# A change to a kernel

A Trainium2 kernel in raw Bass. Each change is traced through the code before it is run; then its result is given, and at the end why.

## The inputs

From the reference program:

~~~python
D_MODEL = 1024
BATCH = 1
SEQ = 512
DEPTH = 2
N_META = 16
EPS = 1e-6
D_RNN = D_MODEL
RNN_BLOCKS = 4
RNN_BLOCK = D_RNN // RNN_BLOCKS
RNN_CONV = 4
LRU_C = 8.0
D_SC = D_MODEL
SC_CONV = 3
MLA_HEADS = 8
QK_NOPE = 128
QK_ROPE = 64
QK_HEAD = QK_NOPE + QK_ROPE
V_HEAD = 128
Q_LORA = 384
KV_LORA = 256
D_ATT = MLA_HEADS * V_HEAD
ROPE_THETA = 10000.0
Q_BLOCK = 128
N_BRANCH = 3
IN_SPLITS = (D_RNN, D_RNN, D_SC, D_SC, D_SC, D_SC, Q_LORA, KV_LORA, QK_ROPE, D_ATT, N_BRANCH * D_MODEL)
N_IN = sum(IN_SPLITS)
kernel_name = "hybrid_rglru_shortconv_mla_gated"
_drawn_inputs = setup_inputs
def setup_inputs(seed: int = 0) -> dict:
    key = jax.random.key(seed)
    ks = jax.random.split(key, 32)
    def nrm(k, shape, scale):
        return jax.random.normal(k, shape, jnp.float32) * scale
    def gain(k, shape):
        return 1.0 + 0.05 * jax.random.normal(k, shape, jnp.float32)
    a8 = jax.random.uniform(ks[10], (DEPTH, D_RNN), jnp.float32, 0.9, 0.999)
    a_base = a8 ** (1.0 / LRU_C)
    rg_lambda = jnp.log(a_base) - jnp.log1p(-a_base)
    return {
        "x": nrm(ks[0], (BATCH, SEQ, D_MODEL), 1.0),
        "meta": nrm(ks[1], (N_META, D_MODEL), 1.0),
        "norm_g": gain(ks[2], (DEPTH, D_MODEL)),
        "w_in": nrm(ks[3], (DEPTH, D_MODEL, N_IN), D_MODEL ** -0.5),
        "rg_conv_w": nrm(ks[4], (DEPTH, RNN_CONV, D_RNN), RNN_CONV ** -0.5),
        "rg_conv_b": nrm(ks[5], (DEPTH, D_RNN), 0.02),
        "rg_wa": nrm(ks[6], (DEPTH, RNN_BLOCKS, RNN_BLOCK, RNN_BLOCK), RNN_BLOCK ** -0.5),
        "rg_ba": nrm(ks[7], (DEPTH, D_RNN), 0.02),
        "rg_wx": nrm(ks[8], (DEPTH, RNN_BLOCKS, RNN_BLOCK, RNN_BLOCK), RNN_BLOCK ** -0.5),
        "rg_bx": nrm(ks[9], (DEPTH, D_RNN), 0.02),
        "rg_lambda": rg_lambda,
        "rg_out": nrm(ks[11], (DEPTH, D_RNN, D_MODEL), D_RNN ** -0.5),
        "sc_conv_w": nrm(ks[12], (DEPTH, SC_CONV, D_SC), SC_CONV ** -0.5),
        "sc_out": nrm(ks[13], (DEPTH, D_SC, D_MODEL), D_SC ** -0.5),
        "mla_cq_g": gain(ks[14], (DEPTH, Q_LORA)),
        "mla_w_uq": nrm(ks[15], (DEPTH, Q_LORA, MLA_HEADS * QK_HEAD), Q_LORA ** -0.5),
        "mla_ckv_g": gain(ks[16], (DEPTH, KV_LORA)),
        "mla_w_uk": nrm(ks[17], (DEPTH, KV_LORA, MLA_HEADS * QK_NOPE), KV_LORA ** -0.5),
        "mla_w_uv": nrm(ks[18], (DEPTH, KV_LORA, MLA_HEADS * V_HEAD), KV_LORA ** -0.5),
        "mla_qnorm_g": gain(ks[19], (DEPTH, QK_HEAD)),
        "mla_knorm_g": gain(ks[20], (DEPTH, QK_HEAD)),
        "mla_out": nrm(ks[21], (DEPTH, D_ATT, D_MODEL), D_ATT ** -0.5),
        "gate_b": nrm(ks[22], (DEPTH, N_BRANCH, D_MODEL), 0.02),
        "w_out": nrm(ks[23], (DEPTH, D_MODEL, D_MODEL), D_MODEL ** -0.5),
    }
def setup_inputs(seed=0):
    import zlib
    import numpy as np
    out = dict(_drawn_inputs(seed))
    spreads = {}
    factors = {'rg_ba': 28.105,
     'rg_bx': 8.0,
     'mla_cq_g': 8.0,
     'mla_ckv_g': 8.0,
     'mla_qnorm_g': 8.0,
     'mla_knorm_g': 8.0,
     'gate_b': 8.0}
    for name, (base, spread) in spreads.items():
        noise = np.random.default_rng([zlib.crc32(name.encode()), seed]).standard_normal(out[name].shape)
        drawn = base * np.exp(spread * noise) if base else spread * noise
        out[name] = __import__('jax').numpy.asarray(drawn.astype(out[name].dtype))
    for name, factor in factors.items():
        out[name] = (out[name] * factor).astype(out[name].dtype)
    return out
~~~

## The kernel

This version passes the check below. Parts that the changes do not touch are left out, as marked.

~~~python
from contextlib import ExitStack
import numpy as np
import concourse.bass as bass
from concourse import mybir
F32 = mybir.dt.float32
F32R = mybir.dt.float32r
ALU = mybir.AluOpType
ACT = mybir.ActivationFunctionType
AX = mybir.AxisListType
P = 128
DEPTH = 2
D = 1024
KT = D // P
META = 16
T = 512 + META
HALF = T // 2
HEADS = 8
PAIRS = HEADS // 2
NOPE, ROPE, VHEAD = 128, 64, 128
QLAT, KVLAT = 384, 256
KQ, KV = QLAT // P, KVLAT // P
QK = NOPE + ROPE
EPS = 1e-6
SCALE = QK ** -0.5
# ... lines 25 to 27 left out
TOK = 106
NTOK = -(-T // TOK)
# ... lines 30 to 38 left out
LO_PIECES = 4
X_CHUNKS = 4
(NORM_G, CW0, CW1, CW2, CW3, CB, BA, BX, LAM, SW0, SW1, SW2, GB0, GB1, GB2) = range(15)
NPARAM = 15
# ... lines 43 to 49 stand in the diff
    "NORM": [("stat", 3, "norm_mm"), ("spread", 3, "norm_mm")],
    "CQ": [("kv0", 0, "unit_used"), ("kv1", 1, "unit_used"), ("q0", 2, "unit_used"), ("kr", 0, "unit_used"),
# ... lines 52 to 58 stand in the diff
            ("g1", 0, "unit_used"), ("b1", 1, "unit_used"), ("ga1", 0, "unit_used"), ("av1", 1, "att_mm")],
    "RG": [("x0", 0, "unit_used"), ("x1", 1, "unit_used"), ("g0", 2, "unit_used"), ("g1", 3, "unit_used"),
           ("a0", 0, "rg_mm"), ("a1", 1, "rg_mm"), ("i0", 2, "rg_mm"), ("i1", 3, "rg_mm"),
           ("mg0", 0, "unit_used"), ("mg1", 1, "unit_used"), ("my0", 2, "unit_used"), ("my1", 3, "unit_used")],
    "OUT": [],
}
for _s in ("MR", "MS"):
    TILES[_s] = [("g0", 0, "unit_used"), ("g1", 1, "unit_used"), ("y0", 2, "unit_used"), ("y1", 3, "unit_used")]
SIGNALS = {
    "x_ready": ("NORM", 8), "x_squared": ("NORM", 8), "x_summed": ("NORM", 7), "norm_mm": ("NORM", 2),
    "xg_hi": ("NORM", 8), "xg_lo": ("NORM", 8), "n_rms": ("NORM", 1), "n_diag": ("NORM", 5), "x_floor": ("NORM", 1),
    "rinv": ("NORM", 1), "h_full": ("NORM", 8), "h_hi": ("NORM", 8), "h_lo": ("NORM", 8),
    "cq_mm": ("CQ", 4), "kv_summed": ("CQ", 1), "q_lat_summed": ("CQ", 1), "kr_sum": ("CQ", 1), "kr_normed": ("CQ", 1), "kv_ms": ("CQ", 1),
    "kv_rms": ("CQ", 1), "kv_rinv": ("CQ", 1), "kv_diag": ("CQ", 5), "lat_squared": ("CQ", 5), "kr_sq": ("CQ", 1),
# ... lines 73 to 79 stand in the diff
    "gatt_tanh": ("ATT", 2), "scores": ("ATT", 10), "row_max": ("ATT", 10), "row_bias": ("ATT", 10),
    "probs": ("ATT", 10), "row_rinv": ("ATT", 10), "probs_scaled": ("ATT", 10), "turned": ("ATT", 10),
    "turned_hi": ("ATT", 10), "turned_lo": ("ATT", 10), "att_hi": ("ATT", 2), "att_lo": ("ATT", 2),
    "lam_abs": ("NORM", 1), "lam_exp": ("NORM", 1), "merged_R": ("MR", 2), "scb_hi": ("MR", 2), "scb_lo": ("MR", 2), "merged_S": ("MS", 2), "merged_hi": ("MS", 2), "merged_lo": ("MS", 2),
# ... lines 84 to 90 left out
AHEAD = {"unit_used": RING, "unit_split": STAGING, "rope_split": 1, "ab_split": 1, "rg_mm": 1, "att_mm": 1,
# ... lines 92 to 94 left out
    before = sum(of(s) for s in names[:names.index(stage)])
    return before, sum(of(s) for s in names)
# ... lines 97 to 100 left out
def build(nc, xt, w_units, w_pair, params, hparams, consts, rope, stream):
    with ExitStack() as ctx:
        def sb(name, shape, dt=F32, scope=ctx):
            return scope.enter_context(nc.sbuf_tensor(name, shape, dt))
        sems = {}
        def sem(name):
            if name not in sems:
                sems[name] = ctx.enter_context(nc.semaphore(name))
            return sems[name]
        def at(name, l, i, k):
            stage, per = SIGNALS[name]
            return sem(name), l * (STAGES[stage][0] * per) + i * per + (k + AHEAD.get(name, 0))
        def ready(stage, l, i, tile):
            names = [t[0] for t in TILES[stage]]
            n = names.index(tile)
            signal = TILES[stage][n][2]
            k = sum(t[2] == signal for t in TILES[stage][:n + 1])
            if signal == "unit_used":
                return sem(signal), unit_value(stage, l, i, k) + RING
            return at(signal, l, i, k)
        def slot_of(stage, tile):
            return next(t[1] for t in TILES[stage] if t[0] == tile)
        def slot_free(stage, l, i, tile):
            names = [t[0] for t in TILES[stage]]
            n, s = (0, tile) if isinstance(tile, int) else (names.index(tile), slot_of(stage, tile))
# ... lines 126 to 129 left out
        def freed(stage, tile):
            return sem(f"slot_free{slot_of(stage, tile)}")
        def was_read(stage, l, i, tile):
            s, before = slot_free(stage, l, i, tile)
            return s, before + 1
# ... lines 135 to 144 left out
        pv = sb("channel_params", [P, DEPTH * NPARAM * KT])
        hp = sb("head_params", [P, DEPTH * NHPARAM])
        decay_neg = sb("decay_neg", [P, DEPTH * KT])
# ... lines 148 to 153 stand in the diff
        token = sb("token", [P, 16])
        ident_r, causal_r = sb("ident_r", [TOK, TOK], F32R), sb("causal_r", [TOK, TOK], F32R)
        spare = [sb(f"spare{n}", [P, T]) for n in range(2)]
# ... lines 157 to 163 left out
        with ExitStack() as att:
# ... lines 165 to 167 left out
            qn_hi, qn_lo = a("qn_hi", [P, 2, T]), a("qn_lo", [P, 2, T])
            kn_hi, kn_lo = a("kn_hi", [P, 2, T]), a("kn_lo", [P, 2, T])
            qr_both = a("qr_hi_and_lo", [P, 2, T])
            kr_hi, kr_lo = a("kr_hi", [P, 2, T]), a("kr_lo", [P, 2, T])
            v_hi, v_lo = a("v_hi", [TOK, NTOK, 2 * VHEAD]), a("v_lo", [TOK, NTOK, 2 * VHEAD])
# ... lines 173 to 176 left out
            with ExitStack() as early:
                ct = [sb(f"early{n}", [P, T], F32, early) for n in range(8)]
        SCONV = 3
        with ExitStack() as tail:
            sb("att_hole", [P, 83264 // 4], F32, tail)
            s_c, s_g, s_acc = (sb(name, [P, T], F32, tail) for name in ("sc_c", "sc_gate", "sc_acc"))
            s_pad = sb("sc_pad", [P, T + SCONV - 1], F32, tail)
# ... lines 184 to 215 left out
        ps = ctx.enter_context(nc.psum_tensor("slots", [P, 4, 2, 512], F32))
# ... lines 217 to 219 left out
        def slot(s):
            return ps[:, s, :, 0:HALF]
        def halves(ap):
            return ap.rearrange("p (a b) -> p a b", a=2)
# ... lines 224 to 231 left out
        def hparam(l, which):
            return hp[:, bass.ds(l * NHPARAM + which, 1)]
# ... lines 234 to 320 left out
                pool.wait_ge(sem("unit_used"), unit_value(stage, l, i, j) + 1)
# ... lines 322 to 357 left out
                            sem("q_summed"), 1)
# ... lines 359 to 374 left out
        def _(pe):
# ... lines 376 to 394 left out
            def free(stage, l, i, name):
                pe.wait_ge(*slot_free(stage, l, i, name))
                return ps[:, slot_of(stage, name)]
            def tiles(buf):
                return lambda k: buf[:, k, :]
            def dense(stage, l, i, name, j, x_hi, x_lo, tile_there=None, kept_only=False, ks=range(KT)):
# ... lines 401 to 403 left out
                for k in ks:
# ... lines 405 to 410 left out
                    mm = product(out, hi, lo, tiles(x_hi), tiles(x_lo), KT, range(k, k + 1), kept_only)
                turns, per, left = STAGES[stage]
                if ks[-1] == KT - 1:
                    mm.then_inc(sem("unit_used"), 1 + left * (j == per - 1))
            def token_sums(out, groups):
                for g_, t in [(g_, t) for g_ in range(len(groups)) for t in range(NTOK)]:
                    t0, nt_ = TOKS[t]
                    mm = pe.matmul(out[0:nt_, g_, t:t + 1], groups[g_][:, t0:t0 + nt_], ones[0:groups[g_].shape[0], 0:1],
                                   start=True, stop=True)
                return mm
            def spread(out, diag, tile_there):
                pe.wait_ge(*tile_there(NTOK - 1))
                for a_ in range(2):
                    mm = pe.matmul(out[:, a_, 0:HALF], ones[0:TOK, :], diag[0:TOK, a_ * HALF:(a_ + 1) * HALF],
                                   start=True, stop=True)
                return mm
            def spread_sum(out, squares):
                for a_ in range(2):
                    mm = pe.matmul(out[:, a_, 0:HALF], ones[0:squares.shape[0], :],
                                   squares[:, a_ * HALF:(a_ + 1) * HALF], start=True, stop=True)
                return mm
            def scores(l, p, h, i):
# ... lines 433 to 435 left out
                for bank, k0, k1 in chunks:
# ... lines 437 to 440 left out
                    for m, (q, k) in enumerate(parts):
                        mm = pe.matmul(bank[:, 0:k1 - k0], q[:, q0:q0 + nq], k[:, k0:k1], start=(m == 0),
                                       stop=(m == 4 and not masked))
                    if masked:
                        mm = pe.matmul(bank[:, q0 - k0:keys - k0], ident_r[0:nq, 0:nq],
                                       causal_r[0:nq, 0:nq], start=False, stop=True)
                mm.then_inc(sem("scores"), 1)
            def turn(l, p, h, i):
# ... lines 449 to 453 left out
                for j in range(i + 1):
                    k0, nk = TOKS[j]
                    bank, col = (0, j * TOK) if j < 4 else (1, 0)
                    mm = pe.transpose(ps[0:nk, 3, bank, col:col + nq], probs[0:nq, k0:k0 + nk],
                                      ident[0:nq, 0:nq])
                mm.then_inc(sem("turned"), 1)
            def attend(l, p, h):
                out = free("ATT", l, p, f"av{h}")
                pe.wait_ge(*at("turned_lo", l, p, 5 * h + 5))
                for j, (k0, nk) in enumerate(TOKS):
                    for a_ in range(2):
# ... lines 465 to 468 left out
                        for n, (v, pt) in enumerate(((v_hi, pt_hi), (v_hi, pt_lo), (v_lo, pt_hi))):
                            mm = pe.matmul(out[:, a_, q0 - a_ * HALF:q1 - a_ * HALF],
# ... lines 471 to 473 left out
                mm.then_inc(sem("att_mm"), 1)
            for l in range(DEPTH):
                def latent(name, j, ks=range(KT)):
                    if l > 0 and j < 3:
                        pe.wait_ge(sem("x_ready"), l * KT + (KT // 2 + slot_of("CQ", name) + 1))
# ... lines 479 to 484 left out
                out = free("NORM", l, 0, "stat")
# ... lines 486 to 488 left out
                out = free("NORM", l, 0, "spread")
                spread(out, n_diag, lambda t: at("n_diag", l, 0, t + 1)).then_inc(sem("norm_mm"), 1)
                latent("kr", 3)
                out = free("CQ", l, 0, "stat_kv")
# ... lines 493 to 495 left out
                out = free("CQ", l, 0, "spread_kv")
                spread(out, n_diag, lambda t: at("kv_diag", l, 0, t + 1)).then_inc(sem("cq_mm"), 1)
                latent("q2", 5)
                out = free("CQ", l, 0, "sum_kr")
                spread_sum(out, kr_sq[0:ROPE]).then_inc(sem("cq_mm"), 1)
                out = free("CQ", l, 0, "stat_q")
                pe.wait_ge(*at("q_lat_summed", l, 0, 1))
                pe.wait_ge(*at("lat_squared", l, 0, KV + 3))
                for t0, nt_ in TOKS:
                    t = t0 // TOK
                    for n, squares in enumerate((q_lat_sq[0], q_lat_sq[2])):
                        mm = pe.matmul(out[0:nt_, 0, t:t + 1], squares[:, t0:t0 + nt_], ones[:, 0:1],
                                       start=(n == 0), stop=(n == 1))
# ... lines 509 to 515 stand in the diff
                    def values(name, toks):
                        out = free("ATT", l, p, name)
                        pe.wait_ge(*at("probs" if name == "va" else "turned_lo", l, p, 0))
                        for t in toks:
                            t0, nt_ = TOKS[t]
                            for k in range(KV):
                                cols = slice((4 + 2 * k) * P, (6 + 2 * k) * P)
                                for n, (x, w) in enumerate(((kv_hi, w_hi), (kv_hi, w_lo), (kv_lo, w_hi))):
                                    mm = pe.matmul(out[0:nt_, t % 4 // 2, (t % 2) * 256:(t % 2) * 256 + 256],
                                                   x[:, k, t0:t0 + nt_], w[0][:, cols],
                                                   start=(k == 0 and n == 0), stop=(k == KV - 1 and n == 2))
                        return mm
                    values("va", range(4)).then_inc(sem("att_mm"), 1)
                    for h in range(2):
                        out = free("ATT", l, p, f"kn{h}")
# ... lines 531 to 546 stand in the diff
                            tiles(cq_hi), tiles(cq_lo), KQ).then_inc(sem("att_mm"), 1)
                    filled = [0]
                    def fill(ks):
                        for _ in range(ks):
# ... lines 551 to 553 left out
                            if k == 0:
                                free("ATT", l, p, name)
                            hi, lo = unit_ready("ATT", l, p, 2 + u)
                            mm = product(ps[:, slot_of("ATT", name)], hi, lo, tiles(h_hi), tiles(h_lo), KT,
                                         range(k, k + 1), l == DEPTH - 1 and name[:-1] in ("g", "b", "ga"))
                            if k == KT - 1:
                                mm.then_inc(sem("unit_used"), 1)
                    fill(FILLS[0])
                    stat = free("ATT", l, p, "stat_q")
                    pe.wait_ge(*at("q_summed", l, p, 2))
                    token_sums(stat, ct[0:2]).then_inc(sem("att_mm"), 1)
                    fill(FILLS[1])
# ... lines 566 to 568 left out
                    pe.wait_ge(*was_read("ATT", l, p, "stat_q"))
                    for n in range(10):
                        scores(l, p, n // 5, n % 5)
                        fill(FILLS[n + 2])
# ... lines 573 to 584 left out
                with pe.Fori(0, 4) as i:
# ... lines 586 to 588 left out
                    for n, names in enumerate((("a0", "a1"), ("i0", "i1"))):
# ... lines 590 to 592 left out
                        for k in range(2):
                            if n == 0:
                                pe.wait_ge(*at("rx_lo", l, i, k + 1))
                            for m, out in enumerate(outs):
                                mm = product(out, blk(ab_hi, 2 * n + m), blk(ab_lo, 2 * n + m),
# ... lines 598 to 607 left out
                with pe.Fori(0, 2) as i:
                    for m in range(4):
# ... lines 610 to 612 left out
                        for k in range(KT):
                            if m == 0:
                                pe.wait_ge(*at("merged_lo", l, k // 2, k % 2 + 1))
                            mm = product(ps[:, m], hi, lo, tiles(m_hi), tiles(m_lo), KT, range(k, k + 1),
                                         l == DEPTH - 1)
                        mm.then_inc(sem("unit_used"), 1)
        @block.scalar
        def _(act):
            def roots(stage, l, i, name, dst, width, first):
                nl = TOKS[-1][1]
                src = ps[:, slot_of(stage, name), 0]
                act.wait_ge(*ready(stage, l, i, name))
                act.activation(dst[0:TOK, 0:4], src[0:TOK, 0:4], ACT.Sqrt, bias=eps[0:TOK],
                               scale=1.0 / width).then_inc(sem(first), 1)
                act.activation(dst[0:nl, 4:5], src[0:nl, 4:5], ACT.Sqrt, bias=eps[0:nl],
                               scale=1.0 / width).then_inc(freed(stage, name), 1)
            def turn_halves(dst, src, signal):
                for first, second in ((0, 1), (1, 0)):
                    for h in range(2):
                        rows, other = (slice(ROPE * h + ROPE // 2 * n, ROPE * h + ROPE // 2 * (n + 1))
                                       for n in (first, second))
                        act.dma_start(dst[rows], src[other]).then_inc(sem(signal), 16)
            def x_upper(l, c):
                act.activation(xg_hi[:, c, :], xm[:, c, :], ACT.Identity, bias=zero,
                               scale=param(l, NORM_G, c)).then_inc(sem("xg_hi"), 1)
            def x_square(l, c):
                if c >= 4:
                    act.wait_ge(*at("x_summed", l, 0, max(1, c - 4)))
                act.activation(x_sq[c % 4][:], xm[:, c, :], ACT.Square).then_inc(sem("x_squared"), 1)
# ... lines 642 to 649 left out
            act.activation(token[:, 14:15], zero, ACT.Sqrt).then_inc(sem("table_sqrt"), 1)
            act.wait_ge(sem("gains_in"), 16)
            for k in range(KT):
                act.wait_ge(sem(f"x_in{k * X_CHUNKS // KT}"), 16)
                x_upper(0, k)
            for k in range(KT):
# ... lines 656 to 661 stand in the diff
                    act.wait_ge(*ready("CQ", l, 0, f"kv{n}"))
                    src = slot(slot_of("CQ", f"kv{n}"))
                    act.activation(halves(kv_sq[n][:]), src, ACT.Square).then_inc(sem("lat_squared"), 1)
                    act.activation(halves(kv_gained[n][:]), src, ACT.Identity, bias=zero,
                                   scale=hparam(l, CKV_G + n)).then_inc(freed("CQ", f"kv{n}"), 1)
                def q_latent(n):
                    act.wait_ge(*ready("CQ", l, 0, f"q{n}"))
                    src = slot(slot_of("CQ", f"q{n}"))
                    act.activation(halves(q_lat_sq[n][:]), src, ACT.Square).then_inc(sem("lat_squared"), 1)
                    act.activation(halves(cq_hi[:, n, :]), src, ACT.Identity, bias=zero,
                                   scale=hparam(l, CQ_G + n)).then_inc(sem("cq_hi"), 1)
                def h_upper(k):
                    act.wait_ge(*at("h_full", l, 0, k + 1))
                    act.activation(h_hi[:, k, :], h_tile[k % 3][:], ACT.Copy).then_inc(sem("h_hi"), 1)
# ... lines 676 to 683 left out
                act.wait_ge(*ready("CQ", l, 0, "kr"))
                act.activation(halves(kr_gained[:]), slot(slot_of("CQ", "kr")), ACT.Identity, bias=zero,
                               scale=hparam(l, KR_G)).then_inc(sem("kr_gained"), 1)
                act.activation(halves(kr_sq), slot(slot_of("CQ", "kr")), ACT.Square).then_inc(freed("CQ", "kr"), 1)
                act.wait_ge(*at("kv_ms", l, 0, 1))
                act.wait_ge(*was_read("CQ", l, 0, "stat_kv"))
                act.activation(q_ms[:, 0:NTOK], q_ms[:, 0:NTOK], ACT.Sqrt, bias=zero[0:TOK]).then_inc(sem("kv_rms"), 1)
# ... lines 691 to 694 left out
                for n in range(KV):
                    act.wait_ge(*(at("kv_full", l, 0, 1) if n == 0 else was_read("CQ", l, 0, "spread_kv")))
                    act.activation(kv_hi[:, n, :], kv_gained[n][:], ACT.Copy).then_inc(sem("kv_hi"), 1)
# ... lines 698 to 703 left out
                with act.Fori(0, PAIRS) as p:
                    act.activation(token[:, 14:15], zero, ACT.Sqrt).then_inc(sem("table_sqrt"), 1)
                    act.wait_ge(*ready("ATT", l, p, "va"))
                    act.activation(v_hi[:, 0:4, :].rearrange("p (a b) c -> p a (b c)", a=2),
# ... lines 708 to 730 stand in the diff
                    act.activation(halves(ct[7][:]), slot(slot_of("ATT", "qr")), ACT.Identity, bias=zero,
                                   scale=hparam(l, QR_G)).then_inc(freed("ATT", "qr"), 1)
                    act.wait_ge(*was_read("ATT", l, p, "qr"))
# ... lines 734 to 739 stand in the diff
                        act.activation(halves(s_c[:]), slot(slot_of("ATT", f"c{s}")), ACT.Copy).then_inc(
                            freed("ATT", f"c{s}"), 1)
                    sc_copy(0)
                    for h in range(2):
                        act.wait_ge(*at("kr_scaled", l, p, h + 1))
                        act.activation(kr_hi[:, h, :], ct[4 + h][:], ACT.Copy).then_inc(sem("krp_hi"), 1)
                    act.wait_ge(*at("qr_full", l, p, 1))
                    for h in range(2):
                        rows = slice(ROPE * h, ROPE * h + ROPE)
                        act.activation(qr_both[rows, h, :], ct[7][rows], ACT.Copy).then_inc(sem("qr_hi"), 1)
                    act.wait_ge(*at("q_ms", l, p, 3))
                    act.wait_ge(*was_read("ATT", l, p, "stat_q"))
                    act.activation(q_ms[:], q_ms[:], ACT.Sqrt, bias=zero[0:TOK]).then_inc(sem("q_rms"), 1)
                    act.activation(token[:, 13:14], zero, ACT.Exp).then_inc(sem("table_exp"), 1)
                    def gate(n):
                        act.wait_ge(*ready("ATT", l, p, f"ga{n}"))
                        act.activation(kept_halves(l, gatt[n]), kept_slot(l, slot_of("ATT", f"ga{n}")), ACT.Tanh,
                                       scale=0.5).then_inc(
                            sem("gatt_tanh"), 1)
                    def soften(n):
# ... lines 760 to 764 left out
                        src = ps[0:nq, 2, 0, 0:keys] if whole else ps[0:nq, 2, :, 0:HALF]
# ... lines 766 to 788 left out
                    def sc_tanh(s):
# ... lines 790 to 792 left out
                        act.activation(kept_halves(l, s_g[:]), kept_slot(l, slot_of("ATT", f"g{s}")), ACT.Tanh,
                                       scale=0.5).then_inc(
# ... lines 795 to 818 left out
                def gates(stage, i, name, y, which):
                    for n in range(2):
                        act.wait_ge(*ready(stage, l, i, f"{name}{n}"))
                        act.wait_ge(*slot_free(stage, l, i, f"{y}{n}"))
                        act.activation(kept_halves(l, g_t[n][:]), kept_slot(l, n), ACT.Tanh,
                                       bias=param(l, which, i * 2 + n),
                                       scale=0.5).then_inc(freed(stage, f"{name}{n}"), 1)
# ... lines 826 to 832 left out
                with act.Fori(0, 4) as i:
# ... lines 834 to 844 left out
                    for s in range(2):
                        act.wait_ge(*ready("RG", l, i, f"a{s}"))
                        act.activation(halves(rr[s][:]), slot(s), ACT.Tanh, scale=0.5,
                                       bias=param(l, BA, i * 2 + s)).then_inc(freed("RG", f"a{s}"), 1)
# ... lines 849 to 888 left out
        def _(dve):
            def lo_part(dst, full, hi, signal):
                dve.tensor_tensor(dst, full, hi.bitcast(F32), ALU.subtract).then_inc(sem(signal), 1)
# ... lines 892 to 919 left out
            for l in range(DEPTH):
# ... lines 921 to 989 left out
                dve.wait_ge(*was_read("CQ", l, 0, "sum_kr"))
                dve.tensor_tensor(halves(kr_sum), halves(kr_sum), slot(slot_of("NORM", "spread")), ALU.mult).then_inc(
                    sem("kr_sum"), 1)
                dve.wait_ge(*at("kr_sum", l, 0, 1))
                dve.tensor_tensor(halves(kr_sum), halves(kr_sum), slot(slot_of("NORM", "spread")), ALU.mult).then_inc(
                    freed("NORM", "spread"), 1)
                dve.wait_ge(*ready("CQ", l, 0, "stat_q"))
                stat = ps[:, slot_of("CQ", "stat_q"), 0]
                dve.scalar_tensor_tensor(q_floor[0:TOK, 0:4], stat[0:TOK, 0:4], 1.0 / QLAT, x_floor[0:TOK, 0:4],
                                         ALU.mult, ALU.add).then_inc(sem("q_floor"), 1)
                dve.scalar_tensor_tensor(q_floor[0:nl, 4:5], stat[0:nl, 4:5], 1.0 / QLAT, x_floor[0:nl, 4:5],
                                         ALU.mult, ALU.add).then_inc(freed("CQ", "stat_q"), 1)
# ... lines 1002 to 1008 left out
                dve.memset(s_pad[:, 0:SCONV - 1], 0.0).then_inc(sem("sc_pad"), 1)
                dve.wait_ge(*at("sc_pad", l, 0, 1))
                for h in range(2):
                    other = slice(ROPE * (1 - h), ROPE * (1 - h) + ROPE)
                    dve.memset(kr_lo[other, h, :].bitcast(F32), 0.0).then_inc(sem("kr_blank"), 1)
                with dve.Fori(0, PAIRS) as p:
                    dve.wait_ge(*at("v_hi", l, p, 1))
                    dve.tensor_tensor(v_lo[:, 0:4, :].rearrange("p (a b) c -> p a (b c)", a=2),
                                      ps[0:TOK, slot_of("ATT", "va")],
                                      v_hi[:, 0:4, :].rearrange("p (a b) c -> p a (b c)", a=2).bitcast(F32),
                                      ALU.subtract).then_inc(freed("ATT", "va"), 1)
                    nl = TOKS[4][1]
                    dve.wait_ge(*at("v_hi", l, p, 2))
# ... lines 1022 to 1027 stand in the diff
                        dve.tensor_tensor(halves(ct[4 + h][:]), slot(slot_of("ATT", f"sum_k{h}")), halves(kr_sum),
                                          ALU.add).then_inc(freed("ATT", f"sum_k{h}"), 1)
                    def k_inverse(h):
                        dve.wait_ge(*at("k_rms", l, p, h + 1))
# ... lines 1032 to 1041 stand in the diff
                        dve.wait_ge(*at("k_rinv", l, p, h + 1))
                        dve.tensor_tensor(ct[2 + h][:], ct[2 + h][:], ct[4 + h][:], ALU.mult).then_inc(
                            sem("k_full"), 1)
                        dve.wait_ge(*at("k_full", l, p, h + 1))
                        dve.tensor_tensor(ct[4 + h][:], kr_full, ct[4 + h][:], ALU.mult).then_inc(
                            sem("kr_scaled"), 1)
                    dve.wait_ge(sem("qr_turned"), l * (64 * PAIRS) + p * 64 + 64)
                    dve.tensor_tensor(ct[7][:], ct[7][:], rope_cos, ALU.mult).then_inc(sem("qr_cos"), 1)
# ... lines 1050 to 1052 left out
                    dve.tensor_tensor(ct[7][:], ct[7][:], spare[0][:], ALU.add).then_inc(sem("qr_full"), 1)
                    dve.wait_ge(*ready("ATT", l, p, "stat_q"))
                    dve.wait_ge(*at("q_floor", l, 0, 1))
                    dve.wait_ge(*was_read("CQ", l, 0, "stat_q"))
                    for h in range(2):
                        c = h * NTOK
                        stat = ps[:, slot_of("ATT", "stat_q"), h]
                        dve.scalar_tensor_tensor(q_ms[:, c:c + 4], q_floor[0:TOK, 0:4], EPS * QK, stat[0:TOK, 0:4],
                                                 ALU.mult, ALU.add).then_inc(sem("q_ms"), 1)
# ... lines 1062 to 1070 stand in the diff
                        if h == 0:
                            dve.wait_ge(*at("kr_blank", l, 0, 2))
                        lo_part(kr_lo[rows, h, :], ct[4 + h][rows], kr_hi[rows, h, :], "krp_lo")
                    for h in range(2):
                        rows = slice(ROPE * h, ROPE * h + ROPE)
                        other = slice(ROPE * (1 - h), ROPE * (1 - h) + ROPE)
                        dve.wait_ge(*at("qr_hi", l, p, h + 1))
                        lo_part(qr_both[other, h, :], ct[7][rows], qr_both[rows, h, :], "qr_lo")
# ... lines 1079 to 1081 left out
                    def gate(n):
                        dve.wait_ge(*at("gatt_tanh", l, p, n + 1))
                        dve.scalar_tensor_tensor(kept_halves(l, gatt[n]), kept_halves(l, gatt[n]), 1.0,
                                                 kept_slot(l, slot_of("ATT", f"ga{n}")), ALU.add,
                                                 ALU.mult).then_inc(freed("ATT", f"ga{n}"), 1)
                    def row_bias(n):
# ... lines 1088 to 1090 left out
                        src = ps[0:nq, 2, 0, 0:keys] if whole else ps[0:nq, 2, :, 0:HALF]
# ... lines 1092 to 1104 left out
                    def turned_part(n):
# ... lines 1106 to 1113 left out
                        dve.tensor_tensor(lo[:, :, 0:nq], src[:, :, 0:nq], hi[:, :, 0:nq].bitcast(F32),
                                          ALU.subtract).then_inc(done, 1)
                        if i == 4:
                            c0 = 4 * PT_STEP + q0
                            dve.tensor_tensor(pt_lo[0:nq, c0:c0 + nq], ps[0:nq, 3, 1, 0:nq],
                                              pt_hi[0:nq, c0:c0 + nq].bitcast(F32), ALU.subtract).then_inc(
                                                  sem("turned_lo"), 1)
                    def head_gate(h):
                        dve.wait_ge(*ready("ATT", l, p, f"av{h}"))
                        dve.wait_ge(*was_read("ATT", l, p, f"ga{h}"))
                        dve.scalar_tensor_tensor(halves(spare[h][:]), slot(slot_of("ATT", f"av{h}")), 0.5,
                                                 halves(gatt[h]), ALU.mult,
                                                 ALU.mult).then_inc(freed("ATT", f"av{h}"), 1)
# ... lines 1127 to 1137 stand in the diff
                            dve.wait_ge(*was_read("ATT", l, p, f"x{s}"))
                            dve.wait_ge(sem("sc_stored"), l * (16 * KT) + p * 32 + (16 * s + 16))
                            dve.tensor_scalar(s_acc[:], s_pad[:, SCONV - 1:], param(l, SW2, c), None,
                                              ALU.mult).then_inc(sem("sc_conv"), 1)
                        else:
                            dve.wait_ge(*at("sc_conv", l, p, 3 * s + m))
                            dve.scalar_tensor_tensor(s_acc[:], s_pad[:, SCONV - 1 - m:SCONV - 1 - m + T],
                                                     param(l, (SW1, SW0)[m - 1], c), s_acc[:], ALU.mult,
                                                     ALU.add).then_inc(sem("sc_conv"), 1)
                    def sc_gate(s):
                        dve.wait_ge(*at("sc_tanh", l, p, s + 1))
                        dve.scalar_tensor_tensor(kept_halves(l, s_g[:]), kept_halves(l, s_g[:]), 1.0,
                                                 kept_slot(l, slot_of("ATT", f"g{s}")), ALU.add, ALU.mult).then_inc(freed("ATT", f"g{s}"), 1)
                    def sc_out(s):
                        dve.wait_ge(*ready("ATT", l, p, f"b{s}"))
                        dve.wait_ge(*was_read("ATT", l, p, f"g{s}"))
                        dve.tensor_tensor(kept_halves(l, s_g[:]), kept_slot(l, slot_of("ATT", f"b{s}")),
                                          kept_halves(l, s_g[:]), ALU.mult).then_inc(freed("ATT", f"b{s}"), 1)
                    def sc_product(s):
                        dve.wait_ge(*was_read("ATT", l, p, f"b{s}"))
# ... lines 1158 to 1164 stand in the diff
                        if n == 0:
                            sc_conv(0, 0)
                            sc_conv(0, 1)
# ... lines 1168 to 1178 left out
                        if n == 7:
                            sc_input(1)
# ... lines 1181 to 1288 left out
                    dve.wait_ge(sem("unit_used"), unit_value("OUT", l, c // 4, c % 4) + (RING + 1))
# ... lines 1290 to 1370 left out
~~~

## The check

Each version is built for the chip and then run in the instruction-level simulator with its race detector on. The run must end, and the outputs must be finite and agree with the reference within bounds. A version can fail by a data race, a semaphore race, a deadlock, NaN or inf, wrong values, a read of memory that it has not written, or a refusal by the build. The simulator fills memory that was never written with NaN and refuses most reads of bytes that still belong to an earlier tile.

## Change 1, to the kernel above

~~~diff
--- before.py
+++ after.py
@@ -43,7 +43,7 @@
 (CQ_G, CKV_G, QN_G, QR_G, KN_G, KR_G) = (0, 3, 5, 6, 7, 8)
 NHPARAM = 9
 FILL = ("c0", "x0", "g0", "b0", "ga0", "c1", "x1", "g1", "b1", "ga1")
-FILLS = (8, 16, 4, 4, 4, 5, 5, 2, 6, 6, 7, 7, 6)
+FILLS = (8, 20, 4, 4, 3, 4, 5, 3, 5, 5, 6, 7, 6)
 STAGES = {"NORM": (1, 0, 0), "CQ": (1, 6, 2), "ATT": (4, 12, 0), "RG": (4, 8, 0), "MR": (4, 4, 0),
           "MS": (4, 4, 0), "OUT": (2, 4, 0)}
 TILES = {
@@ -52,7 +52,7 @@
            ("stat_kv", 1, "cq_mm"), ("q1", 2, "unit_used"), ("spread_kv", 1, "cq_mm"), ("q2", 0, "unit_used"),
            ("sum_kr", 2, "cq_mm"), ("stat_q", 1, "cq_mm")],
     "ATT": [("va", 2, "att_mm"), ("kn0", 0, "att_mm"), ("kn1", 1, "att_mm"), ("vb", 3, "unit_used"),
-            ("sum_k0", 0, "att_mm"), ("sum_k1", 1, "att_mm"), ("qn0", 2, "att_mm"), ("qn1", 3, "unit_used"),
+            ("qn0", 2, "att_mm"), ("qn1", 3, "unit_used"), ("sum_k0", 0, "att_mm"), ("sum_k1", 1, "att_mm"),
             ("qr", 1, "att_mm"), ("stat_q", 3, "att_mm"),
             ("c0", 0, "unit_used"), ("x0", 1, "unit_used"), ("g0", 0, "unit_used"), ("b0", 1, "unit_used"),
             ("ga0", 0, "unit_used"), ("c1", 1, "unit_used"), ("av0", 0, "att_mm"), ("x1", 1, "unit_used"),
@@ -73,7 +73,7 @@
     "kv_full": ("CQ", 1), "kv_hi": ("CQ", 2), "cq_hi": ("CQ", 3), "kv_lo": ("CQ", 2), "kr_gained": ("CQ", 1),
     "q_floor": ("CQ", 1), "kr_cos": ("CQ", 1), "kr_sin": ("CQ", 1), "kr_done": ("CQ", 1),
     "rope_split": ("ATT", 1), "att_mm": ("ATT", 10),
-    "k_squared": ("ATT", 2), "v_hi": ("ATT", 2), "k_sum": ("ATT", 1), "k_rms": ("ATT", 2), "q_summed": ("ATT", 2), "k_rinv": ("ATT", 2), "k_full": ("ATT", 2), "kr_scaled": ("ATT", 2),
+    "k_squared": ("ATT", 2), "k_sq_hi": ("ATT", 2), "k_sq_lo": ("ATT", 2), "v_hi": ("ATT", 2), "k_sum": ("ATT", 1), "k_rms": ("ATT", 2), "q_summed": ("ATT", 2), "k_rinv": ("ATT", 2), "k_full": ("ATT", 2), "kr_scaled": ("ATT", 2),
     "k_hi": ("ATT", 2), "k_lo": ("ATT", 2), "krp_hi": ("ATT", 2), "krp_lo": ("ATT", 2),
     "q_squared": ("ATT", 3), "q_hi": ("ATT", 2), "q_ms": ("ATT", 3), "q_rms": ("ATT", 1), "q_rinv": ("ATT", 1),
     "qr_cos": ("ATT", 1), "qr_sin": ("ATT", 1), "qr_full": ("ATT", 1), "qr_hi": ("ATT", 2), "qr_lo": ("ATT", 2),
@@ -148,6 +148,7 @@
         decay_pos = sb("decay_pos", [P, DEPTH * KT])
         ident = sb("identity", [P, P])
         ones = sb("ones", [P, P])
+        ones_r = sb("ones_r", [P, P], F32R)
         lane_consts = sb("lane_consts", [P, 2 + 2 * NTOK])
         eps, zero = (lane_consts[:, n:n + 1] for n in range(2))
         x_floor, q_floor = (lane_consts[:, 2 + n * NTOK:2 + (n + 1) * NTOK] for n in range(2))
@@ -509,7 +510,7 @@
                 mm.then_inc(sem("cq_mm"), 1)
                 if l == 0:
                     pe.wait_ge(sem("params_in"), 48)
-                    pe.wait_ge(sem("consts_ready"), 2)
+                    pe.wait_ge(sem("consts_ready"), 3)
                 with nc.Fori(0, PAIRS, engines=bass.OrderedEngineSet([pe.engine]), head_slot={pe.engine: 0}) as p:
                     pe.wait_ge(*at("kv_lo", l, 0, KV))
                     hi, lo = unit_ready("ATT", l, p, 0)
@@ -531,16 +532,23 @@
                         product(out, lambda k: hi(2 * h + k), lambda k: lo(2 * h + k), tiles(kv_hi), tiles(kv_lo),
                                 KV).then_inc(sem("att_mm"), 1)
                     values("vb", range(4, 5)).then_inc(sem("unit_used"), 1)
-                    for h in range(2):
-                        out = free("ATT", l, p, f"sum_k{h}")
-                        pe.wait_ge(*at("k_squared", l, p, h + 1))
-                        spread_sum(out, ct[h]).then_inc(sem("att_mm"), 1)
                     pe.wait_ge(*was_read("CQ", l, 0, "q2"))
                     hi, lo = unit_ready("ATT", l, p, 1)
-                    for h in range(2):
+                    def queries(h):
                         out = free("ATT", l, p, f"qn{h}")
                         product(out, lambda k: hi(3 * h + k), lambda k: lo(3 * h + k), tiles(cq_hi), tiles(cq_lo),
                                 KQ).then_inc(sem("unit_used" if h else "att_mm"), 1)
+                    queries(0)
+                    queries(1)
+                    for h in range(2):
+                        out = free("ATT", l, p, f"sum_k{h}")
+                        pe.wait_ge(*at("k_sq_lo", l, p, h + 1))
+                        for a_ in range(2):
+                            cols = slice(a_ * HALF, (a_ + 1) * HALF)
+                            for n, squares in enumerate((kn_hi, kn_lo)):
+                                mm = pe.matmul(out[:, a_, 0:HALF], ones_r[:], squares[:, h, cols], start=(n == 0),
+                                               stop=(n == 1))
+                        mm.then_inc(sem("att_mm"), 1)
                     out = free("ATT", l, p, "qr")
                     pe.wait_ge(*at("rope_split", l, p, 1))
                     product(out, lambda k: wr_hi[:, k * P:(k + 1) * P], lambda k: wr_lo[:, k * P:(k + 1) * P],
@@ -656,6 +664,7 @@
                 x_square(0, k)
             act.wait_ge(sem("params_in"), 48)
             act.activation(ident_r[:], ident[0:TOK, 0:TOK], ACT.Copy).then_inc(sem("consts_ready"), 1)
+            act.activation(ones_r[:], ones[:], ACT.Copy).then_inc(sem("consts_ready"), 1)
             act.activation(causal_r[:], causal[0:TOK, 0:TOK], ACT.Copy).then_inc(sem("consts_ready"), 1)
             for l in range(DEPTH):
                 def kv_latent(n):
@@ -708,23 +717,25 @@
                                    ps[0:TOK, slot_of("ATT", "va")], ACT.Copy).then_inc(sem("v_hi"), 1)
                     for h in range(2):
                         act.wait_ge(*ready("ATT", l, p, f"kn{h}"))
-                        act.activation(halves(ct[h][:]), slot(slot_of("ATT", f"kn{h}")), ACT.Square).then_inc(
+                        act.activation(halves(ct[4 + h][:]), slot(slot_of("ATT", f"kn{h}")), ACT.Square).then_inc(
                             sem("k_squared"), 1)
+                        act.activation(halves(kn_hi[:, h, :]), slot(slot_of("ATT", f"kn{h}")), ACT.Square).then_inc(
+                            sem("k_sq_hi"), 1)
                         act.activation(halves(ct[2 + h][:]), slot(slot_of("ATT", f"kn{h}")), ACT.Identity, bias=zero,
                                        scale=hparam(l, KN_G)).then_inc(freed("ATT", f"kn{h}"), 1)
                     act.wait_ge(*ready("ATT", l, p, "vb"))
                     act.activation(v_hi[0:TOKS[4][1], 4, :], ps[0:TOKS[4][1], slot_of("ATT", "vb"), 0, 0:2 * VHEAD],
                                    ACT.Copy).then_inc(sem("v_hi"), 1)
                     for h in range(2):
-                        act.wait_ge(*was_read("ATT", l, p, f"sum_k{h}"))
-                        act.activation(ct[4 + h][:], ct[4 + h][:], ACT.Sqrt, bias=eps, scale=1.0 / QK).then_inc(
-                            sem("k_rms"), 1)
-                    for h in range(2):
                         act.wait_ge(*ready("ATT", l, p, f"qn{h}"))
                         src = slot(slot_of("ATT", f"qn{h}"))
                         act.activation(halves(ct[h][:]), src, ACT.Square).then_inc(sem("q_squared"), 1)
                         act.activation(halves(qn_hi[:, h, :]), src, ACT.Identity, bias=zero,
                                        scale=hparam(l, QN_G)).then_inc(sem("q_hi"), 1)
+                    for h in range(2):
+                        act.wait_ge(*was_read("ATT", l, p, f"sum_k{h}"))
+                        act.activation(ct[4 + h][:], ct[4 + h][:], ACT.Sqrt, bias=eps, scale=1.0 / QK).then_inc(
+                            sem("k_rms"), 1)
                     act.wait_ge(*ready("ATT", l, p, "qr"))
                     act.activation(halves(ct[6][:]), slot(slot_of("ATT", "qr")), ACT.Square).then_inc(
                         sem("q_squared"), 1)
@@ -734,6 +745,8 @@
                     turn_halves(spare[0][:], ct[7][:], "qr_turned")
                     for h in range(2):
                         act.wait_ge(*at("k_full", l, p, h + 1))
+                        if h == 0:
+                            act.wait_ge(*ready("ATT", l, p, "sum_k1"))
                         act.activation(kn_hi[:, h, :], ct[2 + h][:], ACT.Copy).then_inc(sem("k_hi"), 1)
                     def sc_copy(s):
                         act.wait_ge(*ready("ATT", l, p, f"c{s}"))
@@ -1022,6 +1035,15 @@
                     dve.tensor_tensor(v_lo[0:nl, 4, :], ps[0:nl, slot_of("ATT", "vb"), 0, 0:2 * VHEAD],
                                       v_hi[0:nl, 4, :].bitcast(F32), ALU.subtract).then_inc(freed("ATT", "vb"), 1)
                     for h in range(2):
+                        dve.wait_ge(*at("k_squared", l, p, h + 1))
+                        dve.wait_ge(*at("k_sq_hi", l, p, h + 1))
+                        lo_part(kn_lo[:, h, :], ct[4 + h][:], kn_hi[:, h, :], "k_sq_lo")
+                    for g in range(2):
+                        dve.wait_ge(*at("q_hi", l, p, g + 1))
+                        dve.scalar_tensor_tensor(halves(qn_lo[:, g, :]), slot(slot_of("ATT", f"qn{g}")),
+                                                 hparam(l, QN_G), halves(qn_hi[:, g, :]).bitcast(F32), ALU.mult,
+                                                 ALU.subtract).then_inc(freed("ATT", f"qn{g}"), 1)
+                    for h in range(2):
                         dve.wait_ge(*ready("ATT", l, p, f"sum_k{h}"))
                         if h == 0:
                             dve.wait_ge(*was_read("NORM", l, 0, "spread"))
@@ -1032,10 +1054,6 @@
                         dve.reciprocal(ct[4 + h][:], ct[4 + h][:]).then_inc(sem("k_rinv"), 1)
                     for g in range(2):
                         k_inverse(g)
-                        dve.wait_ge(*at("q_hi", l, p, g + 1))
-                        dve.scalar_tensor_tensor(halves(qn_lo[:, g, :]), slot(slot_of("ATT", f"qn{g}")),
-                                                 hparam(l, QN_G), halves(qn_hi[:, g, :]).bitcast(F32), ALU.mult,
-                                                 ALU.subtract).then_inc(freed("ATT", f"qn{g}"), 1)
                     dve.wait_ge(*at("kr_done", l, 0, 1))
                     for h in range(2):
                         dve.wait_ge(*was_read("ATT", l, p, f"kn{h}"))
@@ -1062,9 +1080,15 @@
                         dve.scalar_tensor_tensor(q_ms[0:nl, c + 4:c + 5], q_floor[0:nl, 4:5], EPS * QK,
                                                  stat[0:nl, 4:5], ALU.mult, ALU.add).then_inc(
                                                      freed("ATT", "stat_q") if h else sem("q_ms"), 1)
+                    def sc_input(s):
+                        dve.wait_ge(*ready("ATT", l, p, f"x{s}"))
+                        dve.wait_ge(*was_read("ATT", l, p, f"c{s}"))
+                        dve.tensor_tensor(halves(s_pad[:, SCONV - 1:]), slot(slot_of("ATT", f"x{s}")),
+                                          halves(s_c[:]), ALU.mult).then_inc(freed("ATT", f"x{s}"), 1)
                     for h in range(2):
                         dve.wait_ge(*at("k_hi", l, p, h + 1))
                         lo_part(kn_lo[:, h, :], ct[2 + h][:], kn_hi[:, h, :], "k_lo")
+                    sc_input(0)
                     for h in range(2):
                         rows = slice(ROPE * h, ROPE * h + ROPE)
                         dve.wait_ge(*at("krp_hi", l, p, h + 1))
@@ -1127,11 +1151,6 @@
                     def head_lo(h):
                         dve.wait_ge(*at("att_hi", l, p, h + 1))
                         lo_part(tile(y_lo, p * 2 + h), spare[h][:], tile(y_hi, p * 2 + h), "att_lo")
-                    def sc_input(s):
-                        dve.wait_ge(*ready("ATT", l, p, f"x{s}"))
-                        dve.wait_ge(*was_read("ATT", l, p, f"c{s}"))
-                        dve.tensor_tensor(halves(s_pad[:, SCONV - 1:]), slot(slot_of("ATT", f"x{s}")),
-                                          halves(s_c[:]), ALU.mult).then_inc(freed("ATT", f"x{s}"), 1)
                     def sc_conv(s, m):
                         c = p * 2 + s
                         if m == 0:
@@ -1158,7 +1177,6 @@
                         dve.wait_ge(*at("sc_conv", l, p, 3 * s + 3))
                         dve.scalar_tensor_tensor(kept(l, s_acc[:]), kept(l, s_acc[:]), 0.5, kept(l, s_g[:]), ALU.mult,
                                                  ALU.mult).then_inc(sem("sc_full"), 1)
-                    sc_input(0)
                     for n in range(10):
                         row_bias(n)
                         scale_rows(n)
~~~

### Trace

1. Hunks in order.
- `FILLS` is retuned.
- `TILES["ATT"]` moves qn0 (slot 2) and qn1 (slot 3) ahead of sum_k0 and sum_k1 (slots 0 and 1).
- `SIGNALS` gains `k_sq_hi` and `k_sq_lo`, 2 per trip.
- `ones_r` is a new `[P, P]` F32R buffer, 512 bytes per partition.
- PE waits `consts_ready` 3, runs the queries before the k sums, and forms the sums from `kn_hi`/`kn_lo` with `ones_r`.
- ACT copies `ones_r`, squares kn into `ct[4+h]` and `kn_hi`, moves the `k_rms` roots after the queries, and waits for sum_k1 before `k_hi`.
- DVE adds `k_sq_lo`, moves the `qn_lo` work earlier, and moves `sc_input(0)` from before the ten-trip loop to between `k_lo` and `krp_lo`.

2. Signal numbering. In table order, att_mm counts va 1, kn0 2, kn1 3, qn0 4, sum_k0 5, sum_k1 6, qr 7, stat_q 8. PE increments in that same order: va, kn0, kn1, `queries(0)`, the two sums, qr, stat_q. For unit_used the order is vb 1 and qn1 2, and PE does vb and then `queries(1)`. Both agree on every trip, since the per-trip totals stay at 10 and 12.

3. Slot numbering. Slot 0 goes kn0, sum_k0, c0; slot 1 goes kn1, sum_k1, qr, x0; slot 2 goes va, qn0; slot 3 goes vb, qn1, stat_q. The order within each slot is unchanged by the swap. No new increment can meet another tile's wait.

4. Does a cycle arise among the moved parts? PE qn0 needs va freed and qn1 needs vb freed; DVE does both before its new block. DVE `k_sq_lo` needs two ACT squares, which need only kn. DVE `qn_lo` needs ACT `q_hi`, now placed before the ACT roots. PE sums wait `k_sq_lo`, already behind DVE. ACT roots wait for sum_k to be read by DVE, after `qn_lo`. The chain runs one way. Had the ACT roots stayed before the queries, DVE would have waited on ACT at `q_hi` and ACT on DVE; the move avoids that.

5. `kn_hi` carries squares and then keys. In trip p+1 ACT writes squares after ready kn0. PE reached kn0 after all of trip p's scores, and the Trainium skill's TensorE page says matmuls start and complete in program order, so the old keys are no longer read. PE reads the squares in sum_k0 and sum_k1. ACT's overwrite at h = 0 waits `ready(... "sum_k1")`, the sixth att_mm, so both sums are finished. For h = 1 the same wait stands earlier on ACT. That suspicion ends at that added line.

6. `kn_lo`: DVE writes the residue, PE reads it in the sums, and DVE overwrites it in `k_lo` after waiting `k_hi`, which lies after the sum_k1 wait. Across trips, `k_squared` of trip p+1 lies behind PE's kn. Both orders hold.

7. `ct[4+h]`: ACT writes the full square, and DVE waits `k_squared` before reading. DVE next writes the sum there only after `ready` of sum_k, which follows `k_sq_lo`. ACT's root follows `was_read` of sum_k. In the next trip ACT rewrites it: DVE's last read is `krp_lo`, a score operand, but PE's wait on it is in the omitted score preparation. At trip 0 any CQ alias of these buffers is also omitted. Nothing printed shows a conflict.

8. `ct[h]` now receives only q squares. Its previous reader is PE `token_sums` of the last trip, finished before this trip's qn0. At the first trip the write comes later than the old k square did. It is no more exposed than before.

9. Arithmetic: square = hi + lo, with hi rounded by the F32R output and lo the DVE difference. Two passes against exact ones give the sum over 128 partitions, `start` on n = 0 and `stop` on n = 1, one group per bank. The following ADD of `kr_sum` is unchanged. Ones survive rounding exactly. Values stay within reach of the reference.

10. `ones_r`: ACT copies `ones` after `params_in` 48. The count becomes ident, ones, causal = 3, matching PE's wait. The writer of `ones` is in omitted lines; PE used `ones` in NORM before its own `params_in` wait, so it may be filled by another route. ACT has waited on `x_summed` by then, but whether that covers the writer is not printed. The 512-byte growth has no printed total to set it against.

11. FILLS sums: 8+20+4+4+3+4+5+3+5+5+6+7+6 = 80 = 10 tiles of 8, and the old one is also 80. New cumulative values are 8, 28, 32, 36, 39, 43, 48, 51, 56, 61, 67, 74, 80; old ones 8, 24, 28, 32, 36, 41, 46, 48, 54, 60, 67, 74, 80.

12. b0 starts at chunk 24, now before any score. It takes slot 1 and needs x0 freed by `sc_input(0)`. Does DVE reach that line without a score? It needs stat_q (PE issued it before this fill), `k_hi`, x0 ready at chunk 16, and c0 read by ACT's `sc_copy(0)`, directly after `k_hi`. None needs anything behind b0. The old DVE place followed the `krp_lo` and `qr_lo` work; the new one frees x0 earlier. No deadlock there.

13. Other starts: ga0 (chunk 32) moves from the fill after scores 2 to that after scores 1 and needs g0 freed by `sc_gate(0)`. x1 (chunk 48) moves from n = 6 to n = 5 and needs c1 freed by ACT. Starts of c1 (n = 3), g1 (n = 7), b1 (n = 8) and ga1 (n = 9) are unchanged. `sc_input(1)` at n = 7 precedes b1. The trips at which ACT and DVE free g0 and c1 are omitted, so these two stay unproved; completion of each tile is never later than before.

14. `s_pad` at the earlier place: the previous reader, `sc_conv` of s = 1, and the writer are both DVE, and `sc_product` waits on DVE for `at("sc_conv", l, p, 3 * s + 3)`, which covers that reader. `s_c` is written by `sc_copy(0)` and guarded by `was_read c0`. ACT's next write waits for c1, whose slot 1 follows b0 and x0.

15. Weighing: the riskiest new access is ACT's key copy over `kn_hi` squares, closed by the `sum_k1` wait. The possible remaining faults are a cycle at ga0 or x1 and an unordered `ones` read, neither shown by a printed line. The forecast is that the version passes, with a deadlock as the main alternative.

Verdict before the run: it passes the check (chance of passing: 73 in 100).

### Result

The version passed the check. It also gave the right result on a Trainium2 chip.

## Why change 1 passed

A near version failed with a data race:

~~~text
RaceCondition: Single-core race (core 0)
WRITE(early0) without proper synchronization with prior op READ(early0) which is DVE instruction #75, but this WRITE is only synchronized with DVE instructions through #73.
Prior Instruction I-8075 : DVE TensorTensor wait:S[k_sq_hi]>=R[DVE_tmp_8065] out=[dt.float32r@kn_lo_set:[[1056, 128], [1, 528]]] in=[dt.float32@early0_set:[[528, 128], [1, 528]], dt.float32@kn_hi_set:[[1056, 128], [1, 528]]] op=AluOpType.subtract  update:S[k_sq_lo]++1
[cut]
~~~

From that version to this one:

~~~diff
--- before.py
+++ after.py
@@ -44,5 +44,5 @@
 NHPARAM = 9
 FILL = ("c0", "x0", "g0", "b0", "ga0", "c1", "x1", "g1", "b1", "ga1")
-FILLS = (8, 20, 4, 4, 4, 4, 5, 2, 5, 5, 6, 7, 6)
+FILLS = (8, 20, 4, 4, 3, 4, 5, 3, 5, 5, 6, 7, 6)
 STAGES = {"NORM": (1, 0, 0), "CQ": (1, 6, 2), "ATT": (4, 12, 0), "RG": (4, 8, 0), "MR": (4, 4, 0),
           "MS": (4, 4, 0), "OUT": (2, 4, 0)}
@@ -718,5 +718,5 @@
                     for h in range(2):
                         act.wait_ge(*ready("ATT", l, p, f"kn{h}"))
-                        act.activation(halves(ct[h][:]), slot(slot_of("ATT", f"kn{h}")), ACT.Square).then_inc(
+                        act.activation(halves(ct[4 + h][:]), slot(slot_of("ATT", f"kn{h}")), ACT.Square).then_inc(
                             sem("k_squared"), 1)
                         act.activation(halves(kn_hi[:, h, :]), slot(slot_of("ATT", f"kn{h}")), ACT.Square).then_inc(
@@ -1038,5 +1038,5 @@
                         dve.wait_ge(*at("k_squared", l, p, h + 1))
                         dve.wait_ge(*at("k_sq_hi", l, p, h + 1))
-                        lo_part(kn_lo[:, h, :], ct[h][:], kn_hi[:, h, :], "k_sq_lo")
+                        lo_part(kn_lo[:, h, :], ct[4 + h][:], kn_hi[:, h, :], "k_sq_lo")
                     for g in range(2):
                         dve.wait_ge(*at("q_hi", l, p, g + 1))
~~~

The easiest place to break it is the buffer holding the full k squares. The change adds a new DVE reader, `lo_part(kn_lo[:, h, :], ct[4 + h][:], ...)`, and moves the queries ahead of the k sums on PE and ACT. ACT's q square still writes `ct[h]` after waiting only for `ready` of `qn0` or `qn1`, which nothing ties to `k_sq_lo`.

In the near version both squares shared `ct[h]`. The message shows this: DVE #75 (I-8075) reads early0 and updates `k_sq_lo`, while the write to early0 is ordered with DVE only through #73. The writer is not named; it is likely ACT's q square for h = 0. The rule, from the message, is that a write must be ordered behind the earlier read.

Before the change PE read the squares in `spread_sum` ahead of the queries, so `ready` of `qn0` covered that read.

Here the square goes to `ct[4 + h]`. DVE overwrites it itself with the k sum, only after `ready` of `sum_k`, which follows PE's wait for `k_sq_lo`, and ACT's root waits for `was_read` of `sum_k`. In the next trip ACT's k square follows PE's `kn0`, whose slot 0 needs `ga1` freed by DVE. That comes after DVE's last `ct[4 + h]` read, at `krp_lo`.

The `FILLS` difference does not bear on the message.

The trace in hindsight. The forecast was right. Step 7 carries the decision: `ct[4+h]` has its next writer on DVE, behind the read. Step 8 notes that `ct[h]` "now receives only q squares" but does not say that sharing it would race, and step 15 ranks the `kn_hi` overwrite as riskiest instead. The fill totals and tile starts in steps 11 to 13 recount correctly.

Steps 7, 8, 10 and 13 rested partly on left-out lines: other users of the `ct` buffers, the writer of `ones`, and the trips that free g0 and c1. The pass settles the doubts over `ones`, ga0 and x1 for this build. Step 7's next-trip doubt closes from printed lines through `ga1` in slot 0.

To carry over. When a value gains a reader on another engine and the stages around it are reordered, list the next writer of that buffer and check that its wait covers the new reader as well as the old one.
